# A change to a kernel

A Trainium2 kernel in Tile for eight cores. Each change is traced through the code before it is run; then its result is given, and at the end why.

## The inputs

From the reference program:

~~~python
D_MODEL = 1024
BATCH = 1
SEQ = 512
DEPTH = 1
LRU_HEADS = 8
LRU_BLOCK = D_MODEL // 8
D_LRU = LRU_HEADS * LRU_BLOCK
CONV_GROUPS = 4
D_CONV = CONV_GROUPS * (D_MODEL // 8)
D_MIX = D_LRU + D_CONV
D_IN = 2 * D_LRU + 3 * D_CONV
IN_SPLITS = (D_LRU, 2 * D_LRU, 2 * D_LRU + D_CONV, 2 * D_LRU + 2 * D_CONV)
LRU_CONV_W = 4
LRU_PADS = ((LRU_CONV_W - 1, 0), (0, LRU_CONV_W - 1))
LRU_C = 8.0
SHORT_CONV_W = 3
PEER_HEADS = 8
PEER_QDIM = 256
PEER_HALF = PEER_QDIM // 2
N_KEYS = 128
N_EXPERTS = N_KEYS * N_KEYS
PEER_TOPK = 16
PEER_CHUNK = 128
LN_EPS = 1e-5
RMS_EPS = 1e-6
ALPHA = (2.0 * DEPTH) ** 0.25
BETA = (8.0 * DEPTH) ** -0.25
kernel_name = "hymba_griffin_shortconv_peer_encoder_block"
_drawn_inputs = setup_float32
def setup_float32(seed: int = 0) -> dict:
    key = jax.random.key(0)
    ks = jax.random.split(key, 28)
    f32 = jnp.float32
    L = DEPTH
    def nrm(k, shape, scale):
        return jax.random.normal(k, shape, f32) * scale
    a0 = jax.random.uniform(ks[10], (L, 2, D_LRU), f32, minval=0.9, maxval=0.999)
    p = a0 ** (1.0 / LRU_C)
    lam = jnp.log(p) - jnp.log1p(-p)
    return {
        "x": nrm(ks[0], (BATCH, SEQ, D_MODEL), 1.0),
        "ln_emb_g": 1.0 + nrm(ks[1], (D_MODEL,), 0.02),
        "ln_emb_b": nrm(ks[2], (D_MODEL,), 0.02),
        "w_in": nrm(ks[3], (L, D_MODEL, D_IN), D_MODEL ** -0.5),
        "lru_conv_w": nrm(ks[4], (L, 2, LRU_CONV_W, D_LRU), LRU_CONV_W ** -0.5),
        "lru_conv_b": nrm(ks[5], (L, 2, D_LRU), 0.01),
        "lru_wa": nrm(ks[6], (L, 2, LRU_HEADS, LRU_BLOCK, LRU_BLOCK), LRU_BLOCK ** -0.5),
        "lru_ba": nrm(ks[7], (L, 2, D_LRU), 0.01),
        "lru_wx": nrm(ks[8], (L, 2, LRU_HEADS, LRU_BLOCK, LRU_BLOCK), LRU_BLOCK ** -0.5),
        "lru_bx": nrm(ks[9], (L, 2, D_LRU), 0.01),
        "lru_lambda": lam,
        "conv_w": nrm(ks[11], (L, SHORT_CONV_W, D_CONV), SHORT_CONV_W ** -0.5),
        "norm_lru_g": 1.0 + nrm(ks[12], (L, D_LRU), 0.02),
        "norm_conv_g": 1.0 + nrm(ks[13], (L, D_CONV), 0.02),
        "w_out": nrm(ks[14], (L, D_MIX, D_MODEL), BETA * D_MIX ** -0.5),
        "ln1_g": 1.0 + nrm(ks[15], (L, D_MODEL), 0.02),
        "ln1_b": nrm(ks[16], (L, D_MODEL), 0.02),
        "peer_wq": nrm(ks[17], (L, D_MODEL, PEER_HEADS * PEER_QDIM), D_MODEL ** -0.5),
        "peer_k1": nrm(ks[18], (L, N_KEYS, PEER_HALF), PEER_HALF ** -0.5),
        "peer_k2": nrm(ks[19], (L, N_KEYS, PEER_HALF), PEER_HALF ** -0.5),
        "peer_u": nrm(ks[20], (L, N_EXPERTS, D_MODEL), D_MODEL ** -0.5),
        "peer_v": nrm(ks[21], (L, N_EXPERTS, D_MODEL), BETA),
        "ln2_g": 1.0 + nrm(ks[22], (L, D_MODEL), 0.02),
        "ln2_b": nrm(ks[23], (L, D_MODEL), 0.02),
    }
def setup_float32(seed=0):
    import zlib
    import numpy as np
    out = dict(_drawn_inputs(seed))
    spreads = {}
    factors = {'lru_ba': 20.279, 'lru_bx': 6.741, 'norm_conv_g': 2.694, 'ln2_g': 7.967, 'ln2_b': 8.217}
    for name, (base, spread) in spreads.items():
        noise = np.random.default_rng([zlib.crc32(name.encode()), seed]).standard_normal(out[name].shape)
        drawn = base * np.exp(spread * noise) if base else spread * noise
        out[name] = __import__('jax').numpy.asarray(drawn.astype(out[name].dtype))
    for name, factor in factors.items():
        out[name] = (out[name] * factor).astype(out[name].dtype)
    return out
def setup_inputs():
    return {k: jnp.asarray(v).astype(jnp.bfloat16) for k, v in setup_float32(0).items()}
~~~

## The kernel

This version passes the check below.

~~~python
from contextlib import ExitStack
import concourse.bass as bass
import concourse.tile as tile
from concourse import mybir
from concourse.masks import make_identity
AF = mybir.ActivationFunctionType
ALU = mybir.AluOpType
AX = mybir.AxisListType
F32 = mybir.dt.float32
BF = mybir.dt.bfloat16
I32 = mybir.dt.int32
FH = mybir.dt.float16
U32 = mybir.dt.uint32
ALPHA = 2.0 ** 0.25
GROUPS = [list(range(8))]
C8 = ("core_a", "core_b", "hbm")
NEG = -3.0e38
def input_shard_spec():
    return {
        "lru_wa": (None, None, C8, None, None),
        "lru_wx": (None, None, C8, None, None),
        "lru_conv_w": (None, None, None, C8),
        "lru_conv_b": (None, None, C8),
        "lru_ba": (None, None, C8),
        "lru_bx": (None, None, C8),
        "lru_lambda": (None, None, C8),
        "conv_w": (None, None, C8),
        "norm_lru_g": (None, C8),
        "norm_conv_g": (None, C8),
        "peer_u": (None, C8, None),
        "peer_v": (None, C8, None),
    }
def kernel(tc, ins, outs):
    nc = tc.nc
    out = outs[0]
    V, A, P, T = nc.vector, nc.scalar, nc.gpsimd, nc.tensor
    pid = nc.sync.partition_id()
    D = nc.sync.dma_start
    es = ExitStack()
    es.enter_context(tc.manual_schedule())
    P0 = es.enter_context(tc.sbuf_pool(name="p0", bufs=1))
    PS = es.enter_context(tc.psum_pool(name="ps", bufs=2))
    def mm(name):
        return PS.tile([128, 512], F32, name=name, tag="mm", bufs=4)
    def sm(name):
        return PS.tile([128, 512], F32, name=name, tag="sm", bufs=2)
    def tp(name, dt=BF):
        return PS.tile([128, 1024], dt, name=name, tag="tp", bufs=2)
    identf = P0.tile([128, 128], F32, name="identf")
    identb = P0.tile([128, 128], BF, name="identb")
    onesf = P0.tile([128, 128], F32, name="onesf")
    onesb = P0.tile([128, 1], BF, name="onesb")
    identh = P0.tile([128, 128], FH, name="identh")
    sel64 = P0.tile([128, 64], BF, name="sel64")
    f64 = P0.tile([128, 64], F32, name="f64")
    f32_ = P0.tile([128, 32], F32, name="f32")
    f16 = P0.tile([128, 16], F32, name="f16")
    pair2 = P0.tile([128, 2, 64], F32, name="pair2")
    pair4 = P0.tile([128, 4, 32], F32, name="pair4")
    sel32 = P0.tile([128, 32], BF, name="sel32")
    iotaI = P0.tile([128, 128], I32, name="iotaI")
    iota16 = P0.tile([128, 16], BF, name="iota16")
    hmask = P0.tile([128, 2], BF, name="hmask")
    yr = P0.tile([128, 8, 64], FH, name="yr")
    ycr = P0.tile([64, 8, 64], FH, name="ycr")
    str_ = P0.tile([128, 8, 2], F32, name="str")
    H1T = P0.tile([128, 8, 8, 64], FH, name="H1T")
    UT = P0.tile([128, 16, 8, 128], BF, name="UT")
    h1 = P0.tile([128, 512], F32, name="h1")
    hT = P0.tile([128, 8, 64], FH, name="hT")
    h1c = P0.tile([128, 4, 256], F32, name="h1c")
    g2 = P0.tile([128, 256], BF, name="g2")
    b2 = P0.tile([128, 256], BF, name="b2")
    kk = P0.tile([128, 2, 128], BF, name="kk")
    kT = P0.tile([128, 2, 128], BF, name="kT")
    rq = es.enter_context(tc.sbuf_pool(name="wqp", bufs=1, side="right"))
    wq = rq.tile([128, 8, 2048], BF, name="wq")
    wqf = wq[:].rearrange("p a c -> p (a c)")
    rs = ExitStack()
    W = rs.enter_context(tc.sbuf_pool(name="wp", bufs=1, side="right"))
    g1 = W.tile([128, 512], BF, name="g1")
    b1 = W.tile([128, 512], BF, name="b1")
    wol = W.tile([128, 8, 1024], BF, name="wol")
    woc = W.tile([64, 8, 1024], BF, name="woc")
    hres = W.tile([128, 512], F32, name="hres")
    e1 = ExitStack()
    E = e1.enter_context(tc.sbuf_pool(name="early", bufs=1))
    make_identity(nc, identf[:])
    V.tensor_copy(identb[:], identf[:])
    zt = P0.tile([128, 512], BF, name="zt")
    V.memset(zt[:], 0.0)
    VG = E.tile([16, 128], BF, name="VG")
    VR = E.tile([21, 128], BF, name="VR")
    xt = E.tile([128, 4, 1024], BF, name="xt")
    win = E.tile([128, 8, 448], BF, name="win")
    wiv = ins["w_in"][0].rearrange("(a p) c -> p a c", p=128)
    def x_load(i):
        D(out=xt[:, i, :], in_=ins["x"][0, i * 128:(i + 1) * 128, :])
    V.memset(VR[:], 0.0)
    vrl = [
        (VR[0:8, :], ins["lru_conv_w"][0].rearrange("d k c -> (d k) c")),
        (VR[8:10, :], ins["lru_conv_b"][0]),
        (VR[14:16, :], ins["lru_lambda"][0]),
        (VR[10:12, :], ins["lru_ba"][0]),
        (VR[12:14, :], ins["lru_bx"][0]),
        (VR[16:17, :], ins["norm_lru_g"][:, :]),
        (VR[17:20, 0:64], ins["conv_w"][0]),
        (VR[20:21, 0:64], ins["norm_conv_g"][:, :]),
    ]
    for o, i_ in vrl:
        nc.gpsimd.dma_start(out=o, in_=i_)
    D(out=VG[0:8, :], in_=ins["ln_emb_g"][:].rearrange("(r c) -> r c", r=8))
    x_load(0)
    D(out=VG[8:16, :], in_=ins["ln_emb_b"][:].rearrange("(r c) -> r c", r=8))
    for i in range(1, 4):
        x_load(i)
    D(out=win[:, :, 0:128], in_=wiv[:, :, bass.ds(pid * 128, 128)])
    wa = E.tile([128, 2, 128], BF, name="wa")
    wx = E.tile([128, 2, 128], BF, name="wx")
    D(out=wa[:], in_=ins["lru_wa"][0].rearrange("d h i j -> i (d h) j"))
    for n, off in enumerate((2560, 3072)):
        D(out=win[:, :, 256 + n * 64:320 + n * 64], in_=wiv[:, :, bass.ds(pid * 64 + off, 64)])
    D(out=wx[:], in_=ins["lru_wx"][0].rearrange("d h i j -> i (d h) j"))
    D(out=win[:, :, 128:256], in_=wiv[:, :, bass.ds(pid * 128 + 1024, 128)])
    D(out=win[:, :, 384:448], in_=wiv[:, :, bass.ds(pid * 64 + 2048, 64)])
    def bcast(t, ap, q):
        n = 1024 // q
        D(out=t[:], in_=ap.rearrange("(q c) -> q c", q=q).unsqueeze(1).to_broadcast([q, 128 // q, n]))
    un = [UT[:, j].rearrange("p a b -> p (a b)") for j in range(16)]
    def u_load(j):
        D(out=un[j], in_=ins["peer_u"][0, j * 128:(j + 1) * 128, :])
    def u_tile(j, eng):
        ps = tp("ups")
        for dt in range(8):
            T.transpose(ps[:, dt * 128:(dt + 1) * 128], un[j][:, dt * 128:(dt + 1) * 128], identb[:])
        src = ps[:].rearrange("p (a b) -> p a b", a=8)
        if eng is A:
            A.copy(UT[:, j, :, :], src)
        else:
            V.tensor_copy(UT[:, j, :, :], src)
    xo = E.tile([128, 512], BF, name="xo")
    g0 = E.tile([128, 512], BF, name="g0")
    b0 = E.tile([128, 512], BF, name="b0")
    for n in range(2):
        D(out=xo[n * 64:(n + 1) * 64, :], in_=ins["x"][0, bass.ds(pid * 64, 64), n * 512:(n + 1) * 512])
    bcast(g0, ins["ln_emb_g"][:], 2)
    bcast(b0, ins["ln_emb_b"][:], 2)
    for j in range(4):
        u_load(j)
    D(out=kk[:, 0, :], in_=ins["peer_k1"][0])
    D(out=kk[:, 1, :], in_=ins["peer_k2"][0])
    D(out=woc[:], in_=ins["w_out"][0, 1024:1536, :].rearrange("(r p) d -> p r d", p=64))
    for n in range(2):
        D(out=wol[:, n * 4:(n + 1) * 4, :],
          in_=ins["w_out"][0, n * 512:(n + 1) * 512, :].rearrange("(r p) d -> p r d", p=128))
    wqv = ins["peer_wq"][0].rearrange("(a p) c -> p a c", p=128)
    def q_cols(t, dt, n):
        return t[:, dt, :].rearrange("p (g n c) -> p g n c", g=2, n=2)[:, :, n, :]
    def q_load(dt, n):
        D(out=q_cols(wq[:], dt, n), in_=q_cols(wqv, dt, n))
    V.memset(onesf[:], 1.0)
    V.memset(onesb[:], 1.0)
    P.iota(iotaI[:], [[1, 128]], base=0, channel_multiplier=0)
    P.iota(iota16[:], [[1, 16]], base=0, channel_multiplier=0, allow_small_or_imprecise_dtypes=True)
    P.memset(h1c[:], 0.0)
    eps = P0.tile([128, 2], F32, name="eps")
    V.memset(eps[:, 0:1], 1e-5)
    V.memset(eps[:, 1:2], 1e-6)
    warm = P0.tile([128, 2], F32, name="warm")
    V.memset(warm[:], 1.0)
    A.activation(warm[:, 0:1], warm[:, 1:2], AF.Sqrt)
    V.tensor_tensor(f64[:], identf[:, 0:64], identf[:, 64:128], ALU.add)
    V.tensor_tensor(f32_[:], f64[:, 0:32], f64[:, 32:64], ALU.add)
    V.tensor_tensor(f16[:], f32_[:, 0:16], f32_[:, 16:32], ALU.add)
    V.tensor_copy(sel64[:], f64[:])
    V.tensor_copy(identh[:], identf[:])
    V.memset(sel32[:], 0.0)
    V.tensor_copy(sel32[:, 0:16], f16[:])
    V.tensor_scalar(pair2[:], f64[:].unsqueeze(1).to_broadcast([128, 2, 64]), 0.5, None, ALU.mult)
    V.tensor_scalar(pair4[:], f32_[:].unsqueeze(1).to_broadcast([128, 4, 32]), 0.25, None, ALU.mult)
    V.memset(hmask[:], 0.0)
    V.memset(hmask[0:64, 0:1], 1.0)
    V.memset(hmask[64:128, 1:2], 1.0)
    def ln_moments(pool, src, name):
        st = pool.tile([128, 6], F32, name=name + "s")
        V.bn_stats(st[:], src)
        m = pool.tile([128, 2], F32, name=name + "m")
        V.bn_aggr(m[:], st[:])
        V.scalar_tensor_tensor(m[:, 1:2], m[:, 0:1], m[:, 0:1], m[:, 1:2], ALU.mult, ALU.add)
        return m
    def ln_var(pool, m, pair, name):
        ps = sm(name + "p")
        T.matmul(ps[:, 0:2], pair[:].rearrange("p a b -> p (a b)"), m[:], start=True, stop=True)
        r = pool.tile([128, 4], F32, name=name + "r")
        V.tensor_copy(r[:, 0:2], ps[:, 0:2])
        V.scalar_tensor_tensor(r[:, 2:3], r[:, 0:1], r[:, 0:1], r[:, 1:2], ALU.mult, ALU.subtract)
        A.activation(r[:, 2:3], r[:, 2:3], AF.Sqrt, scale=-1.0, bias=eps[:, 0:1])
        return r
    def ln_rstd(r):
        V.reciprocal(r[:, 3:4], r[:, 2:3])
        return r[:, 0:1], r[:, 3:4]
    def ln_finish(pool, m, pair, name):
        return ln_rstd(ln_var(pool, m, pair, name))
    def ln_stats(pool, src, pair, name):
        return ln_finish(pool, ln_moments(pool, src, name), pair, name)
    def busy(n):
        ps = sm("busy")
        for _ in range(n):
            T.matmul(ps[:], identb[:], zt[:], start=True, stop=True)
    ones2 = E.tile([5, 128], BF, name="ones2")
    V.memset(ones2[:], 0.0)
    V.memset(ones2[0:2, :], 1.0)
    GB = E.tile([128, 8, 5], BF, name="GB")
    gb16 = E.tile([128, 8], BF, name="gb16")
    V.memset(GB[:], 0.0)
    wg = E.tile([128, 8, 448], BF, name="wg")
    def wscale(c0, n):
        P.tensor_tensor(wg[:, :, c0:c0 + n], win[:, :, c0:c0 + n],
                        gb16[:].unsqueeze(2).to_broadcast([128, 8, n]), ALU.mult)
    mv = E.tile([128, 4, 2], F32, name="mv")
    xT = E.tile([128, 8, 512], BF, name="xT")
    busy(5)
    for i in range(4):
        ps = tp("xps")
        for dt in range(8):
            T.transpose(ps[:, dt * 128:(dt + 1) * 128], xt[:, i, dt * 128:(dt + 1) * 128], identb[:])
        A.copy(xT[:, :, i * 128:(i + 1) * 128], ps[:].rearrange("p (a b) -> p a b", a=8))
        st = E.tile([128, 2, 6], F32, name="st", bufs=2)
        for s in range(2):
            V.bn_stats(st[:, s, :], xt[:, i, s * 512:(s + 1) * 512])
        V.bn_aggr(mv[:, i, :], st[:])
        if i == 0:
            vps = PS.tile([128, 1024], BF, name="vps", tag="sm", bufs=2)
            T.transpose(vps[:, 0:16], VG[:], identb[0:16, 0:16])
            V.tensor_scalar(GB[:, :, 2], vps[:, 0:8], -1.0, None, ALU.mult)
            V.tensor_scalar(GB[:, :, 3], vps[:, 0:8], -1.0, None, ALU.mult)
            V.tensor_copy(GB[:, :, 4], vps[:, 8:16])
            V.tensor_copy(gb16[:], vps[:, 0:8])
        if i == 1:
            busy(1)
    wscale(0, 128)
    wscale(256, 128)
    vps2 = PS.tile([128, 1024], BF, name="vps2", tag="sm", bufs=2)
    T.transpose(vps2[:, 0:21], VR[:], identb[0:21, 0:21])
    std = E.tile([128, 4], F32, name="std")
    A.activation(std[:], mv[:, :, 1], AF.Sqrt, bias=eps[:, 0:1])
    VC = E.tile([128, 21], F32, name="VC")
    hb = E.tile([128, 4], F32, name="hb")
    dw = E.tile([128, 8, 128], BF, name="dw")
    dwc = E.tile([64, 3, 64], BF, name="dwc")
    def col(i, n=128):
        return VC[0:n, i:i + 1]
    def dwk(k0, k1):
        for k in range(k0, k1):
            V.tensor_scalar(dw[:, k, :], identb[:], col(k), None, ALU.mult)
    st5 = E.tile([128, 4, 5], BF, name="st5")
    V.tensor_copy(VC[:], vps2[:, 0:21])
    V.tensor_copy(st5[:, :, 2], mv[:, :, 0])
    V.tensor_tensor(st5[:, :, 3], mv[:, :, 0], st5[:, :, 2], ALU.subtract)
    rstd = E.tile([128, 4], F32, name="rstd")
    V.reciprocal(rstd[:], std[:])
    V.tensor_copy(st5[:, :, 0], rstd[:])
    V.tensor_copy(st5[:, :, 4], std[:])
    V.tensor_tensor(st5[:, :, 1], rstd[:], st5[:, :, 0], ALU.subtract)
    dwk(0, 2)
    CB = E.tile([5, 448], BF, name="CB")
    rowsb = E.tile([5, 512], BF, name="rowsb")
    Rb = E.tile([128, 512], F32, name="Rb")
    def cproj(c0, n):
        ps = sm("cps")
        for dt in range(8):
            T.matmul(ps[0:5, 0:n], GB[:, dt, :], win[:, dt, c0:c0 + n], start=dt == 0, stop=dt == 7)
        return ps
    def cstore(ps, c0, n):
        A.copy(CB[:, c0:c0 + n], ps[0:5, 0:n])
    def zmore(ps, c0, n, d0, d1=8):
        for dt in range(d0, d1):
            T.matmul(ps[0:n, :], wg[:, dt, c0:c0 + n], xT[:, dt, :], start=dt == 0, stop=False)
    def zbegin(c0, n, name, d1=8):
        ps = mm(name)
        zmore(ps, c0, n, 0, d1)
        return ps
    def zend(ps, c0, n):
        T.matmul(ps[0:n, :], CB[:, c0:c0 + n], rowsb[:], start=False, stop=True)
        return ps
    cstore(cproj(0, 128), 0, 128)
    cps = cproj(256, 128)
    zx = zbegin(0, 128, "zx", 5)
    rps = tp("rps")
    for i in range(4):
        T.transpose(rps[0:5, i * 128:(i + 1) * 128], st5[:, i, :], identb[:])
    zmore(zx, 0, 128, 5)
    V.tensor_copy(rowsb[:], rps[0:5, 0:512])
    cstore(cps, 256, 128)
    spl = E.tile([128, 2], F32, name="spl")
    A.activation(spl[:], VC[:, 14:16], AF.Softplus, scale=-1.0)
    c4 = E.tile([128, 2], F32, name="c4")
    Rps = mm("Rps")
    T.matmul(Rps[:], ones2[:], rowsb[:], start=True, stop=True)
    zend(zx, 0, 128)
    A.copy(Rb[:], Rps[:])
    cpg = cproj(128, 128)
    cpb = cproj(384, 64)
    A.activation(warm[:, 0:1], warm[:, 1:2], AF.Exp)
    dwk(2, 4)
    V.tensor_scalar(hb[:], VC[:, 10:14], 0.5, None, ALU.mult)
    col1 = tc.collective(replica_groups=GROUPS, shared_outs=[yr[:], ycr[:], str_[:], H1T[:]], sems=4)
    cc = col1.__enter__()
    sy, sc_, sst, sh = cc.sems
    xrp = E.tile([128, 518], FH, name="xrp")
    P.memset(xrp[:, 0:3], 0.0)
    P.memset(xrp[:, 515:518], 0.0)
    V.tensor_tensor(xrp[:, 3:515], zx[:], Rb[:], ALU.mult)
    dwk(4, 8)
    V.tensor_copy(CB[:, 128:256], cpg[0:5, 0:128])
    V.tensor_copy(CB[:, 384:448], cpb[0:5, 0:64])
    V.tensor_scalar(c4[:], spl[:], -4.0, None, ALU.mult)
    R2 = E.tile([64, 512], F32, name="R2")
    wscale(128, 128)
    wscale(384, 64)
    P.tensor_tensor(R2[:], Rb[0:64, :], Rb[0:64, :], ALU.mult)
    for k in range(3):
        P.tensor_scalar(dwc[:, k, :], identb[0:64, 0:64], col(17 + k, 64), None, ALU.mult)
    pp = E.tile([64, 514], FH, name="pp")[:]
    P.memset(pp[:, 0:1], 0.0)
    P.memset(pp[:, 513:514], 0.0)
    xc = E.tile([128, 2, 512], FH, name="xc")
    pcv = []
    for d in range(2):
        ps = mm("cv")
        for k in range(4):
            o = k + 3 * d
            T.matmul(ps[:], dw[:, d * 4 + k, :], xrp[:, o:o + 512], start=k == 0, stop=k == 3)
        pcv.append(ps)
    A.activation(xc[:, 0, :], pcv[0][:], AF.Identity, bias=col(8))
    V.tensor_scalar(xc[:, 1, :], pcv[1][:], col(9), None, ALU.add)
    xtf = xt[:].rearrange("p a b -> p (a b)")
    th = xtf[:, 0:2048].bitcast(F32).rearrange("p (k t) -> p k t", k=2)
    uu = xtf[:, 2048:3072].bitcast(FH).rearrange("p (k t) -> p k t", k=2)
    ah = xtf[:, 3072:4096].bitcast(FH).rearrange("p (k t) -> p k t", k=2)
    aa = E.tile([128, 2, 512], F32, name="aa")
    a2 = E.tile([128, 2, 512], F32, name="a2")
    hh = E.tile([128, 2, 512], FH, name="hh")
    cxs = E.tile([64, 512], F32, name="cxs")
    pri = []
    for w_, n in ((wa, "r"), (wx, "i")):
        for d in range(2):
            ps = mm("r" + n)
            T.matmul(ps[:], w_[:, d, :], xc[:, d, :], start=True, stop=True)
            pri.append(ps)
    for d in range(2):
        A.activation(th[:, d, :], pri[d][:], AF.Tanh, scale=0.5, bias=hb[:, d:d + 1])
        A.activation(aa[:, d, :], th[:, d, :], AF.Exp, scale=c4[:, d:d + 1], bias=c4[:, d:d + 1])
        V.scalar_tensor_tensor(a2[:, d, :], aa[:, d, :], -0.25, aa[:, d, :], ALU.mult, ALU.mult)
        V.tensor_scalar(a2[:, d, :], a2[:, d, :], 0.25, 1e-30, ALU.add, ALU.max)
    for d in range(2):
        A.activation(uu[:, d, :], pri[2 + d][:], AF.Tanh, scale=0.5, bias=hb[:, 2 + d:3 + d])
        V.scalar_tensor_tensor(uu[:, d, :], uu[:, d, :], 1.0, xc[:, d, :], ALU.add, ALU.mult)
    zcx = zend(zbegin(256, 128, "zcx"), 256, 128)
    zg_ = zend(zbegin(128, 128, "zg"), 128, 128)
    zcb = zend(zbegin(384, 64, "zcb"), 384, 64)
    zg = E.tile([128, 512], F32, name="zg")
    gl = E.tile([128, 512], FH, name="gl")
    zcs = E.tile([64, 512], F32, name="zcs")
    A.copy(cxs[:], zcx[64:128, :])
    A.activation(warm[:, 0:1], warm[:, 1:2], AF.Sqrt)
    for d in range(2):
        A.activation(ah[:, d, :], a2[:, d, :], AF.Sqrt)
    V.tensor_tensor(cxs[:], zcx[0:64, :], cxs[:], ALU.mult)
    P.tensor_tensor(pp[:, 1:513], cxs[:], R2[:], ALU.mult)
    A.copy(zg[:], zg_[:])
    P.tensor_tensor(zg[:], zg[:], Rb[:], ALU.mult)
    A.activation(warm[:, 0:1], warm[:, 1:2], AF.Gelu_apprx_tanh)
    A.activation(gl[:], zg[:], AF.Gelu_apprx_tanh)
    A.copy(zcs[:], zcb[0:64, :])
    P.tensor_tensor(zcs[:], zcs[:], Rb[0:64, :], ALU.mult)
    u_tile(0, A)
    kps = tp("kps")
    for i in range(2):
        T.transpose(kps[:, i * 128:(i + 1) * 128], kk[:, i, :], identb[:])
    A.copy(kT[:], kps[:, 0:256].rearrange("p (a b) -> p a b", a=2))
    pcc = mm("pcc")
    for k in range(3):
        T.matmul(pcc[0:64, :], dwc[:, k, :], pp[:, k:k + 512], start=k == 0, stop=k == 2)
    busy(2)
    V.tensor_tensor(uu[:, 0, :], uu[:, 0, :], ah[:, 0, :], ALU.mult)
    V.tensor_tensor_scan(hh[:, 0, :], aa[:, 0, :], uu[:, 0, :], 0.0, ALU.mult, ALU.add)
    V.tensor_tensor(uu[:, 1, :], uu[:, 1, :], ah[:, 1, :], ALU.mult)
    V.tensor_tensor_scan(hh[:, 1, ::-1], aa[:, 1, ::-1], uu[:, 1, ::-1], 0.0, ALU.mult, ALU.add)
    ycs = E.tile([64, 8, 64], FH, name="ycs")
    ycq = E.tile([64, 512], BF, name="ycq")
    yl = E.tile([128, 512], FH, name="yl")
    yc = E.tile([64, 512], FH, name="yc")
    ys = E.tile([128, 8, 64], FH, name="ys")
    ysq = E.tile([128, 512], BF, name="ysq")
    V.tensor_tensor(yl[:], hh[:, 0, :], hh[:, 1, :], ALU.add)
    V.tensor_tensor(yl[:], yl[:], gl[:], ALU.mult)
    V.tensor_scalar(ys[:].rearrange("p a b -> p (a b)"), yl[:], col(16), None, ALU.mult)
    inc_y = cc.remote_dma_broadcast_einops(yr[:], ys[:], remote_sem=sy, rearrange="R p S f -> S p R f")
    A.activation(ysq[:], yl[:], AF.Square)
    V.tensor_tensor(yc[:], pcc[0:64, :], zcs[:], ALU.mult)
    V.tensor_scalar(ycs[:].rearrange("p a b -> p (a b)"), yc[:], col(20, 64), None, ALU.mult)
    inc_c = cc.remote_dma_broadcast_einops(ycr[:], ycs[:], remote_sem=sc_, rearrange="R p S f -> S p R f")
    sps = sm("sps")
    for n in range(2):
        o = sps[n * 64:(n + 1) * 64, :]
        for j in range(8):
            T.matmul(o[:, 2 * j:2 * j + 1], ysq[:, j * 64:(j + 1) * 64], onesb[:], start=True, stop=True)
    A.activation(ycq[:], yc[:], AF.Square)
    A.activation(warm[:, 0:1], warm[:, 1:2], AF.Sqrt)
    busy(2)
    for n in range(2):
        o = sps[n * 64:(n + 1) * 64, :]
        for j in range(8):
            T.matmul(o[:, 2 * j + 1:2 * j + 2], ycq[:, j * 64:(j + 1) * 64], onesb[0:64, :], start=True, stop=True)
    sts = E.tile([128, 8, 2], F32, name="sts")
    V.tensor_copy(sts[:], sps[:, 0:16].rearrange("p (a b) -> p a b", a=8))
    inc_s = cc.remote_dma_broadcast_einops(str_[:], sts[:], remote_sem=sst, rearrange="R p S f -> S p R f")
    P.memset(un[4][:, 0:1], 0.0)
    cc.wait_inc(sy, inc_y, acquire=[yr[:]])
    cc.wait_inc(sc_, inc_c, acquire=[ycr[:]])
    cc.wait_inc(sst, inc_s, acquire=[str_[:]])
    mu0, rr0 = ln_stats(E, xo[:], pair2, "l0")
    busy(3)
    V.scalar_tensor_tensor(hres[:], xo[:], mu0, g0[:], ALU.subtract, ALU.mult)
    V.scalar_tensor_tensor(hres[:], hres[:], rr0, b0[:], ALU.mult, ALU.add)
    V.tensor_scalar(hres[:], hres[:], ALPHA, None, ALU.mult)
    e1.close()
    L = es.enter_context(tc.sbuf_pool(name="late", bufs=1, reuse_waits="tile"))
    ACTT = L.tile([128, 16, 512], BF, name="ACTT")
    Gr = L.tile([128, 4, 8, 256], BF, name="Gr")
    VV = L.tile([128, 16, 1024], BF, name="VV")
    iota = L.tile([128, 128, 16], BF, name="iota")
    bcast(g1, ins["ln1_g"][0], 2)
    bcast(b1, ins["ln1_b"][0], 2)
    for j in range(4, 6):
        u_load(j)
    for dt in range(8):
        q_load(dt, 0)
    for dt in range(8):
        q_load(dt, 1)
    pl = mm("pl")
    pc = mm("pc")
    for r in range(8):
        for n in range(2):
            T.matmul(pl[n * 64:(n + 1) * 64, :], yr[:, r, :], wol[:, r, n * 512:(n + 1) * 512], start=r == 0, stop=r == 7)
    for r in range(8):
        for n in range(2):
            T.matmul(pc[n * 64:(n + 1) * 64, :], ycr[:, r, :], woc[:, r, n * 512:(n + 1) * 512], start=r == 0, stop=r == 7)
    st2 = W.tile([128, 2], F32, name="st2")
    V.tensor_reduce(st2[:], str_[:].rearrange("p r k -> p k r"), AX.X, ALU.add)
    A.activation(st2[:, 0:1], st2[:, 0:1], AF.Sqrt, scale=1.0 / 1024, bias=eps[:, 1:2])
    A.activation(st2[:, 1:2], st2[:, 1:2], AF.Sqrt, scale=1.0 / 512, bias=eps[:, 1:2])
    rms = W.tile([128, 2], F32, name="rms")
    V.reciprocal(rms[:], st2[:])
    pre = W.tile([128, 512], F32, name="pre")
    V.scalar_tensor_tensor(pre[:], pl[:], rms[:, 0:1], hres[:], ALU.mult, ALU.add)
    V.scalar_tensor_tensor(pre[:], pc[:], rms[:, 1:2], pre[:], ALU.mult, ALU.add)
    u_tile(1, A)
    u_tile(2, A)
    r1 = ln_var(W, ln_moments(W, pre[:], "l1"), pair2, "l1")
    u_tile(3, A)
    busy(5)
    mu, rr = ln_rstd(r1)
    V.scalar_tensor_tensor(h1[:], pre[:], mu, g1[:], ALU.subtract, ALU.mult)
    hi = W.tile([128, 512], FH, name="hi")
    V.scalar_tensor_tensor(hi[:], h1[:], rr, b1[:], ALU.mult, ALU.add)
    V.scalar_tensor_tensor(h1[:], h1[:], rr, b1[:], ALU.mult, ALU.add)
    ps = tp("hps", FH)
    for k in range(4):
        T.transpose(ps[:, k * 128:(k + 1) * 128], hi[:, k * 128:(k + 1) * 128], identh[:])
    A.copy(hT[:].rearrange("p (n k) t -> p k n t", n=2),
           ps[:, 0:512].rearrange("p (k n t) -> p k n t", k=4, n=2))
    inc = cc.remote_dma_broadcast_einops(H1T[:], hT[:], remote_sem=sh, repeat="R p a b -> S p R a b")
    P.memset(un[6][:, 0:1], 0.0)
    cc.wait_inc(sh, inc, acquire=[H1T[:]])
    col1.__exit__(None, None, None)
    P.iota(iota[:], [[1, 128], [0, 16]], base=0, channel_multiplier=0, allow_small_or_imprecise_dtypes=True)
    def v_load(q):
        D(out=VV[:, q * 2:(q + 1) * 2, :],
          in_=ins["peer_v"][0, q * 256:(q + 1) * 256, :].rearrange("(a p) d -> p a d", p=128))
    for j in range(6, 16):
        u_load(j)
    for q in range(8):
        v_load(q)
    for q in range(4):
        for ch in range(4):
            o = (q // 2) * 64 + ch * 16
            D(out=h1c[q * 32:q * 32 + 16, ch, :], in_=h1[o:o + 16, (q % 2) * 256:(q % 2) * 256 + 256])
    bcast(g2, ins["ln2_g"][0], 4)
    bcast(b2, ins["ln2_b"][0], 4)
    rs.close()
    M = es.enter_context(tc.sbuf_pool(name="mid", bufs=1, side="right", reuse_waits="tile"))
    Yr = M.tile([128, 4, 1024], BF, name="Yr")
    FIN = M.tile([128, 4, 8, 256], BF, name="FIN")
    qh = M.tile([128, 1024], FH, name="qh")
    S = M.tile([128, 8, 128], F32, name="S")
    vv = M.tile([128, 8, 16], F32, name="vv")
    ii = M.tile([128, 8, 16], I32, name="ii")
    i_f = M.tile([128, 8, 16], BF, name="i_f")
    cd = M.tile([128, 4, 112], F32, name="cd")
    tv = M.tile([128, 4, 16], F32, name="tv")
    def q_part(qp, b):
        h4, hf = b // 2, b % 2
        for hg in range(2):
            o = ((b % 4) * 2 + hg) * 64
            c = (hg * 4 + h4) * 256 + hf * 128
            for dt in range(8):
                T.matmul(qp[:, o:o + 64], wq[:, dt, c:c + 128], hT[:, dt, :], start=dt == 0, stop=dt == 7)
    def q_out(qp, n):
        A.copy(qh[:, n * 512:(n + 1) * 512], qp[:])
    def scores(n):
        ps = mm("sc")
        for b in range(4):
            o = (n * 4 + b) * 128
            T.matmul(ps[:, b * 128:(b + 1) * 128], qh[:, o:o + 128], kT[:, b % 2, :], start=True, stop=True)
        V.scalar_tensor_tensor(S[:, n * 4:(n + 1) * 4, :].bitcast(I32),
                               ps[:].rearrange("p (a b) -> p a b", a=4).bitcast(I32), -128,
                               iotaI[:].unsqueeze(1).to_broadcast([128, 4, 128]), ALU.bitwise_and, ALU.bitwise_or)
    def topk1(n):
        for b in range(n * 4, n * 4 + 4):
            V.max(vv[:, b, 0:8], S[:, b, :])
            V.match_replace(S[:, b, :], vv[:, b, 0:8], S[:, b, :], NEG)
            V.max(vv[:, b, 8:16], S[:, b, :])
    def topk2(n):
        hs = slice(n * 2, n * 2 + 2)
        v1, v2 = vv[:, n * 4:n * 4 + 4:2, :], vv[:, n * 4 + 1:n * 4 + 4:2, :]
        V.tensor_tensor(cd[:, hs, 0:64].rearrange("p h (a b) -> p h a b", a=4),
                        v1[:, :, 0:4].unsqueeze(3).to_broadcast([128, 2, 4, 16]),
                        v2.unsqueeze(2).to_broadcast([128, 2, 4, 16]), ALU.add)
        V.tensor_tensor(cd[:, hs, 64:112].rearrange("p h (a b) -> p h a b", a=12),
                        v1[:, :, 4:16].unsqueeze(3).to_broadcast([128, 2, 12, 4]),
                        v2[:, :, 0:4].unsqueeze(2).to_broadcast([128, 2, 12, 4]), ALU.add)
        V.scalar_tensor_tensor(cd[:, hs, :].bitcast(I32), cd[:, hs, :].bitcast(I32), -128,
                               iotaI[:, 0:112].unsqueeze(1).to_broadcast([128, 2, 112]),
                               ALU.bitwise_and, ALU.bitwise_or)
        for h in range(n * 2, n * 2 + 2):
            V.max(tv[:, h, 0:8], cd[:, h, :])
            V.match_replace(cd[:, h, :], tv[:, h, 0:8], cd[:, h, :], NEG)
            V.max(tv[:, h, 8:16], cd[:, h, :])
    q0 = mm("q0")
    for b in range(4):
        q_part(q0, b)
    q_out(q0, 0)
    A.activation(warm[:, 0:1], warm[:, 1:2], AF.Gelu)
    col2 = tc.collective(replica_groups=GROUPS, shared_outs=[Gr[:], Yr[:], FIN[:]], sems=12)
    cc = col2.__enter__()
    sems = cc.sems
    def act(j, parts=()):
        ps = mm("ac")
        for dt in range(8):
            T.matmul(ps[:].rearrange("p (r t) -> p r t", r=8), UT[:, j, dt, :], H1T[:, :, dt, :],
                     start=dt == 0, stop=dt == 7)
            if dt % 4 == 3 and len(parts) > dt // 4:
                parts[dt // 4]()
        A.activation(ACTT[:, j, :], ps[:], AF.Gelu)
    u_tile(4, A)
    q1 = mm("q1")
    for b in range(4, 8):
        q_part(q1, b)
    q_out(q1, 1)
    scores(0)
    topk1(0)
    topk2(0)
    u_tile(5, A)
    act(0)
    scores(1)
    topk1(1)
    topk2(1)
    for j in range(1, 4):
        act(j)
    u_tile(6, A)
    act(4)
    u_tile(7, A)
    act(5)
    for j in range(8, 10):
        u_tile(j, A)
    act(6)
    V.tensor_scalar(ii[:], vv[:].bitcast(I32), 127, None, ALU.bitwise_and)
    V.tensor_copy(i_f[:], ii[:])
    val = M.tile([128, 3, 64], BF, name="val")
    ex = M.tile([128, 4, 16], F32, name="ex")
    V.tensor_tensor(ex[:], tv[:], tv[:, :, 0:1].to_broadcast([128, 4, 16]), ALU.subtract)
    A.activation(ex[:], ex[:], AF.Exp)
    pos_ = M.tile([128, 64], I32, name="pos")
    pos = pos_[:]
    V.tensor_scalar(pos, tv[:].rearrange("p h k -> p (h k)").bitcast(I32), 127, None, ALU.bitwise_and)
    s4 = M.tile([128, 64], I32, name="s4")
    s2_ = M.tile([128, 64], I32, name="s2")
    am = M.tile([128, 64], BF, name="am")
    bm = M.tile([128, 64], I32, name="bm")
    bmf = M.tile([128, 64], BF, name="bmf")
    V.tensor_scalar(s4[:], pos, 4, None, ALU.arith_shift_right)
    V.tensor_scalar(s2_[:], pos, 2, None, ALU.arith_shift_right)
    V.scalar_tensor_tensor(am[:], s2_[:], -12.0, s4[:], ALU.add, ALU.max)
    V.tensor_scalar(bm[:], pos, 64.0, 12.0, ALU.is_lt, ALU.mult)
    V.scalar_tensor_tensor(bm[:], bm[:], 3, pos, ALU.bitwise_or, ALU.bitwise_and)
    V.tensor_copy(bmf[:], bm[:])
    for w, (src, off) in enumerate(((am, 0), (bmf, 1))):
        eq = S[:].rearrange("p b k -> p (b k)").bitcast(BF)[:, w * 1024:w * 1024 + 1024].rearrange(
            "p (h k a) -> p h k a", h=4, k=16)
        V.tensor_tensor(eq, src[:].rearrange("p (h k) -> p h k", h=4).unsqueeze(3).to_broadcast([128, 4, 16, 16]),
                        iota16[:].unsqueeze(1).unsqueeze(1).to_broadcast([128, 4, 16, 16]), ALU.is_equal)
        V.tensor_tensor(eq, eq, i_f[:, off::2, :].unsqueeze(2).to_broadcast([128, 4, 16, 16]), ALU.mult)
        with nc.allow_low_precision(reason="sum with a single nonzero term, an integer below 128"):
            V.tensor_reduce(val[:, w, :].rearrange("p (h k) -> p h k", h=4), eq, AX.X, ALU.add)
    zz = M.tile([128, 4], F32, name="zz")
    V.tensor_reduce(zz[:], ex[:], AX.X, ALU.add)
    V.reciprocal(zz[:], zz[:])
    V.tensor_tensor(val[:, 2, :].rearrange("p (h k) -> p h k", h=4), ex[:],
                    zz[:].unsqueeze(2).to_broadcast([128, 4, 16]), ALU.mult)
    pad = M.tile([128, 3, 2, 64], BF, name="pad")
    V.tensor_tensor(pad[:], val[:].unsqueeze(2).to_broadcast([128, 3, 2, 64]),
                    hmask[:].unsqueeze(1).unsqueeze(3).to_broadcast([128, 3, 2, 64]), ALU.mult)
    for j in range(7, 10):
        u_tile(j + 3, A)
        act(j)
    for j in range(13, 16):
        u_tile(j, A)
    ips = sm("ips")
    for q in range(3):
        T.matmul(ips[:, q * 64:(q + 1) * 64], pad[:, q, :, :].rearrange("p a b -> p (a b)"), sel64[:], start=True, stop=True)
    ID = M.tile([128, 3, 64], BF, name="ID")
    V.tensor_copy(ID[:], ips[:, 0:192].rearrange("p (a b) -> p a b", a=3))
    def wqv_(o):
        return wqf[:, o * 2048:(o + 1) * 2048]
    onehot = {}
    def hot(ch):
        o1 = wqv_(ch % 2).rearrange("p (i t) -> p i t", t=16)
        o2 = wqv_(2 + ch % 2).rearrange("p (i t) -> p i t", t=16)
        ts = slice(ch * 16, (ch + 1) * 16)
        def bc(q):
            return ID[:, q, ts].unsqueeze(1).to_broadcast([128, 128, 16])
        V.tensor_tensor(o1, iota[:], bc(0), ALU.is_equal)
        V.tensor_tensor(o2, iota[:], bc(1), ALU.is_equal)
        V.tensor_tensor(o1, o1, bc(2), ALU.mult)
        onehot[ch] = (o1, o2)
    def gate_part(ch, t4):
        def run():
            o1, o2 = onehot[ch]
            gs = wqv_(4 + ch % 2).rearrange("p (c i t) -> p c i t", c=8, i=16)
            ps = sm("gp")
            for t in range(4):
                tt = t4 * 4 + t
                T.matmul(ps[:, t * 128:(t + 1) * 128], o2[:, :, tt], o1[:, :, tt], start=True, stop=True)
            A.copy(gs[:, :, :, t4 * 4:t4 * 4 + 4].rearrange("p c i t -> p t (c i)"),
                   ps[:].rearrange("p (t c) -> p t c", t=4))
        return run
    def gsend(ch):
        gs = wqv_(4 + ch % 2).rearrange("p (c f) -> p c f", c=8)
        return cc.remote_dma_broadcast_einops(Gr[:, ch, :, :], gs, remote_sem=sems[ch], rearrange="R p S f -> S p R f")
    def gwait(ch, inc):
        cc.wait_inc(sems[ch], inc, acquire=[Gr[:, ch, :, :]])
    gas = {}
    def gact(ch, half):
        if half == 0:
            gas[ch] = wqv_(6 + ch % 2).rearrange("p (j r t) -> p j r t", j=16, r=8)
        js = slice(half * 8, half * 8 + 8)
        V.tensor_tensor(gas[ch][:, js], Gr[:, ch, :, :].rearrange("p r (j t) -> p j r t", j=16)[:, js],
                        ACTT[:].rearrange("p j (r t) -> p j r t", r=8)[:, js, :, ch * 16:(ch + 1) * 16], ALU.mult)
    hot(0)
    hot(1)
    act(10, [gate_part(0, 0), gate_part(0, 1)])
    act(11, [gate_part(0, 2), gate_part(0, 3)])
    gi = [gsend(0)]
    hot(2)
    act(12, [gate_part(1, 0), gate_part(1, 1)])
    act(13, [gate_part(1, 2), gate_part(1, 3)])
    gi.append(gsend(1))
    gwait(0, gi[0])
    gact(0, 0)
    hot(3)
    act(14)
    act(15)
    gact(0, 1)
    A.activation(warm[:, 0:1], warm[:, 1:2], AF.Sqrt)
    fin_inc = {}
    def vpart(ch, py, j0, j1):
        ga = gas[ch]
        for j in range(j0, j1):
            for n in range(2):
                T.matmul(py[n][:], ga[:, j, :, :].rearrange("p r t -> p (r t)"), VV[:, j, n * 512:(n + 1) * 512],
                         start=j == 0, stop=j == 15)
    def vsend(ch, py):
        yo = wqv_(ch % 2)[:, 0:1024]
        A.copy(yo[:, 0:512], py[0][:])
        V.tensor_copy(yo[:, 512:1024], py[1][:])
        return cc.remote_dma_broadcast_einops(Yr[:, ch, :], yo, remote_sem=sems[4 + ch],
                                              rearrange="R (S p) f -> S (R p) f")
    x2t = {}
    def ln2a(ch):
        pf = sm("pf")
        for q in range(4):
            T.matmul(pf[q * 32:(q + 1) * 32, 0:256], sel32[:], Yr[:, ch, q * 256:(q + 1) * 256], start=True, stop=True)
        x2 = M.tile([128, 256], F32, name="x2", bufs=2)
        V.scalar_tensor_tensor(x2[:], h1c[:, ch, :], ALPHA, pf[:, 0:256], ALU.mult, ALU.add)
        x2t[ch] = (x2, ln_moments(M, x2[:], f"l2{ch}"))
    def ln2b(ch):
        x2, m = x2t[ch]
        mu, rr = ln_finish(M, m, pair4, f"l2{ch}")
        V.scalar_tensor_tensor(x2[:], x2[:], mu, g2[:], ALU.subtract, ALU.mult)
        fo = M.tile([128, 256], BF, name="fo", bufs=2)
        V.scalar_tensor_tensor(fo[:], x2[:], rr, b2[:], ALU.mult, ALU.add)
        fin_inc[ch] = cc.remote_dma_broadcast_einops(FIN[:, ch, :, :], fo[:], remote_sem=sems[8 + ch],
                                                     repeat="R p f -> S p R f")
    ov = out[0].rearrange("(r c t) (q d) -> c q t r d", r=8, c=4, q=4)
    def store(ch):
        cc.wait_inc(sems[8 + ch], fin_inc[ch], acquire=[FIN[:, ch, :, :]])
        for q in range(4):
            D(out=ov[ch, q], in_=FIN[q * 32:q * 32 + 16, ch, :, :])
    for ch in range(4):
        py = [mm("y0"), mm("y1")]
        if ch == 0:
            for k in range(2):
                for t4 in range(4):
                    vpart(ch, py, k * 4 + t4, k * 4 + t4 + 1)
                    gate_part(2 + k, t4)()
                gi.append(gsend(2 + k))
                gwait(1 + k, gi[1 + k])
            vpart(ch, py, 8, 10)
        else:
            vpart(ch, py, 0, 5)
        if ch > 0:
            cc.wait_inc(sems[3 + ch], yinc, acquire=[Yr[:, ch - 1, :]])
            ln2a(ch - 1)
        if ch > 0:
            vpart(ch, py, 5, 10)
            ln2b(ch - 1)
        if ch < 3:
            gact(ch + 1, 0)
            gact(ch + 1, 1)
        vpart(ch, py, 10, 16)
        if ch == 0:
            gwait(3, gi[3])
        yinc = vsend(ch, py)
        if ch > 0:
            store(ch - 1)
    cc.wait_inc(sems[7], yinc, acquire=[Yr[:, 3, :]])
    ln2a(3)
    ln2b(3)
    store(3)
    col2.__exit__(None, None, None)
    es.close()
~~~

## The check

Each version is built for the chip and then run in the instruction-level simulator with its race detector on. The run must end, and the outputs must be finite and agree with the reference within bounds. A version can fail by a data race, a semaphore race, a deadlock, NaN or inf, wrong values, a read of memory that it has not written, or a refusal by the build. The simulator fills memory that was never written with NaN and refuses most reads of bytes that still belong to an earlier tile. Tile gives a tile its slot at its first write; tiles of one tag take their slots in the order in which the code first writes them, while other ready work may be reordered; a deadlock over slots is found when the kernel is built. The race detector takes semaphore waits and drains, with what follows from them, as order. Queue order serves between TensorE's matmuls and transposes, except in the row-tile case below; on another engine it does not order a compute instruction's write after an earlier compute instruction's read, whatever the distance. It also counts as data races, when nothing orders them, two engines on one PSUM bank and 32-partition quadrant, reads included; two matmuls from different row tiles of one tiling mode into one bank and quadrant; and two Pool instructions in which different Q7 cores both read or both write the same 16 partitions, the cores being counted from each operand's start partition. A wait on an engine's compute instruction covers its earlier compute instructions. Most reads of SBUF or PSUM bytes last written under another tensor's name are refused, padding included.

## Change 1, to the kernel above

~~~diff
--- before.py
+++ after.py
@@ -90,31 +90,33 @@
     zt = P0.tile([128, 512], BF, name="zt")
     V.memset(zt[:], 0.0)
     VG = E.tile([16, 128], BF, name="VG")
-    VR = E.tile([21, 128], BF, name="VR")
+    VR = E.tile([12, 128], BF, name="VR")
+    VS = E.tile([9, 128], BF, name="VS")
     xt = E.tile([128, 4, 1024], BF, name="xt")
     win = E.tile([128, 8, 448], BF, name="win")
     wiv = ins["w_in"][0].rearrange("(a p) c -> p a c", p=128)
     def x_load(i):
         D(out=xt[:, i, :], in_=ins["x"][0, i * 128:(i + 1) * 128, :])
-    V.memset(VR[:], 0.0)
+    V.memset(VS[:], 0.0)
     vrl = [
         (VR[0:8, :], ins["lru_conv_w"][0].rearrange("d k c -> (d k) c")),
         (VR[8:10, :], ins["lru_conv_b"][0]),
-        (VR[14:16, :], ins["lru_lambda"][0]),
-        (VR[10:12, :], ins["lru_ba"][0]),
-        (VR[12:14, :], ins["lru_bx"][0]),
-        (VR[16:17, :], ins["norm_lru_g"][:, :]),
-        (VR[17:20, 0:64], ins["conv_w"][0]),
-        (VR[20:21, 0:64], ins["norm_conv_g"][:, :]),
+        (VR[10:12, :], ins["lru_lambda"][0]),
+        (VS[0:2, :], ins["lru_ba"][0]),
+        (VS[2:4, :], ins["lru_bx"][0]),
+        (VS[4:5, :], ins["norm_lru_g"][:, :]),
+        (VS[5:8, 0:64], ins["conv_w"][0]),
+        (VS[8:9, 0:64], ins["norm_conv_g"][:, :]),
     ]
     for o, i_ in vrl:
         nc.gpsimd.dma_start(out=o, in_=i_)
     D(out=VG[0:8, :], in_=ins["ln_emb_g"][:].rearrange("(r c) -> r c", r=8))
     x_load(0)
     D(out=VG[8:16, :], in_=ins["ln_emb_b"][:].rearrange("(r c) -> r c", r=8))
-    for i in range(1, 4):
-        x_load(i)
+    x_load(1)
     D(out=win[:, :, 0:128], in_=wiv[:, :, bass.ds(pid * 128, 128)])
+    x_load(2)
+    x_load(3)
     wa = E.tile([128, 2, 128], BF, name="wa")
     wx = E.tile([128, 2, 128], BF, name="wx")
     D(out=wa[:], in_=ins["lru_wa"][0].rearrange("d h i j -> i (d h) j"))
@@ -160,9 +162,6 @@
         D(out=q_cols(wq[:], dt, n), in_=q_cols(wqv, dt, n))
     V.memset(onesf[:], 1.0)
     V.memset(onesb[:], 1.0)
-    P.iota(iotaI[:], [[1, 128]], base=0, channel_multiplier=0)
-    P.iota(iota16[:], [[1, 16]], base=0, channel_multiplier=0, allow_small_or_imprecise_dtypes=True)
-    P.memset(h1c[:], 0.0)
     eps = P0.tile([128, 2], F32, name="eps")
     V.memset(eps[:, 0:1], 1e-5)
     V.memset(eps[:, 1:2], 1e-6)
@@ -191,14 +190,14 @@
     def ln_var(pool, m, pair, name):
         ps = sm(name + "p")
         T.matmul(ps[:, 0:2], pair[:].rearrange("p a b -> p (a b)"), m[:], start=True, stop=True)
-        r = pool.tile([128, 4], F32, name=name + "r")
-        V.tensor_copy(r[:, 0:2], ps[:, 0:2])
-        V.scalar_tensor_tensor(r[:, 2:3], r[:, 0:1], r[:, 0:1], r[:, 1:2], ALU.mult, ALU.subtract)
-        A.activation(r[:, 2:3], r[:, 2:3], AF.Sqrt, scale=-1.0, bias=eps[:, 0:1])
-        return r
-    def ln_rstd(r):
-        V.reciprocal(r[:, 3:4], r[:, 2:3])
-        return r[:, 0:1], r[:, 3:4]
+        r = pool.tile([128, 2], F32, name=name + "r")
+        V.tensor_scalar(r[:, 0:1], ps[:, 0:1], ps[:, 0:1], ps[:, 1:2], ALU.mult, ALU.subtract)
+        A.activation(r[:, 0:1], r[:, 0:1], AF.Sqrt, scale=-1.0, bias=eps[:, 0:1])
+        return ps[:, 0:1], r
+    def ln_rstd(mr):
+        mu, r = mr
+        V.reciprocal(r[:, 1:2], r[:, 0:1])
+        return mu, r[:, 1:2]
     def ln_finish(pool, m, pair, name):
         return ln_rstd(ln_var(pool, m, pair, name))
     def ln_stats(pool, src, pair, name):
@@ -236,12 +235,10 @@
             V.tensor_scalar(GB[:, :, 3], vps[:, 0:8], -1.0, None, ALU.mult)
             V.tensor_copy(GB[:, :, 4], vps[:, 8:16])
             V.tensor_copy(gb16[:], vps[:, 0:8])
-        if i == 1:
-            busy(1)
     wscale(0, 128)
     wscale(256, 128)
     vps2 = PS.tile([128, 1024], BF, name="vps2", tag="sm", bufs=2)
-    T.transpose(vps2[:, 0:21], VR[:], identb[0:21, 0:21])
+    T.transpose(vps2[:, 0:12], VR[:], identb[0:12, 0:12])
     std = E.tile([128, 4], F32, name="std")
     A.activation(std[:], mv[:, :, 1], AF.Sqrt, bias=eps[:, 0:1])
     VC = E.tile([128, 21], F32, name="VC")
@@ -254,7 +251,7 @@
         for k in range(k0, k1):
             V.tensor_scalar(dw[:, k, :], identb[:], col(k), None, ALU.mult)
     st5 = E.tile([128, 4, 5], BF, name="st5")
-    V.tensor_copy(VC[:], vps2[:, 0:21])
+    V.tensor_copy(VC[:, 0:12], vps2[:, 0:12])
     V.tensor_copy(st5[:, :, 2], mv[:, :, 0])
     V.tensor_tensor(st5[:, :, 3], mv[:, :, 0], st5[:, :, 2], ALU.subtract)
     rstd = E.tile([128, 4], F32, name="rstd")
@@ -293,7 +290,7 @@
     V.tensor_copy(rowsb[:], rps[0:5, 0:512])
     cstore(cps, 256, 128)
     spl = E.tile([128, 2], F32, name="spl")
-    A.activation(spl[:], VC[:, 14:16], AF.Softplus, scale=-1.0)
+    A.activation(spl[:], VC[:, 10:12], AF.Softplus, scale=-1.0)
     c4 = E.tile([128, 2], F32, name="c4")
     Rps = mm("Rps")
     T.matmul(Rps[:], ones2[:], rowsb[:], start=True, stop=True)
@@ -303,25 +300,30 @@
     cpb = cproj(384, 64)
     A.activation(warm[:, 0:1], warm[:, 1:2], AF.Exp)
     dwk(2, 4)
-    V.tensor_scalar(hb[:], VC[:, 10:14], 0.5, None, ALU.mult)
+    vps3 = PS.tile([128, 1024], BF, name="vps3", tag="sm", bufs=2)
+    T.transpose(vps3[:, 0:9], VS[:], identb[0:9, 0:9])
     col1 = tc.collective(replica_groups=GROUPS, shared_outs=[yr[:], ycr[:], str_[:], H1T[:]], sems=4)
     cc = col1.__enter__()
     sy, sc_, sst, sh = cc.sems
     xrp = E.tile([128, 518], FH, name="xrp")
+    P.iota(iotaI[:], [[1, 128]], base=0, channel_multiplier=0)
+    P.iota(iota16[:], [[1, 16]], base=0, channel_multiplier=0, allow_small_or_imprecise_dtypes=True)
     P.memset(xrp[:, 0:3], 0.0)
     P.memset(xrp[:, 515:518], 0.0)
     V.tensor_tensor(xrp[:, 3:515], zx[:], Rb[:], ALU.mult)
     dwk(4, 8)
     V.tensor_copy(CB[:, 128:256], cpg[0:5, 0:128])
     V.tensor_copy(CB[:, 384:448], cpb[0:5, 0:64])
+    V.tensor_copy(VC[:, 12:21], vps3[:, 0:9])
+    V.tensor_scalar(hb[:], VC[:, 12:16], 0.5, None, ALU.mult)
     V.tensor_scalar(c4[:], spl[:], -4.0, None, ALU.mult)
     R2 = E.tile([64, 512], F32, name="R2")
     wscale(128, 128)
     wscale(384, 64)
     P.tensor_tensor(R2[:], Rb[0:64, :], Rb[0:64, :], ALU.mult)
+    pp = E.tile([64, 514], FH, name="pp")[:]
     for k in range(3):
         P.tensor_scalar(dwc[:, k, :], identb[0:64, 0:64], col(17 + k, 64), None, ALU.mult)
-    pp = E.tile([64, 514], FH, name="pp")[:]
     P.memset(pp[:, 0:1], 0.0)
     P.memset(pp[:, 513:514], 0.0)
     xc = E.tile([128, 2, 512], FH, name="xc")
@@ -348,6 +350,7 @@
             ps = mm("r" + n)
             T.matmul(ps[:], w_[:, d, :], xc[:, d, :], start=True, stop=True)
             pri.append(ps)
+    m0 = ln_moments(E, xo[:], "l0")
     for d in range(2):
         A.activation(th[:, d, :], pri[d][:], AF.Tanh, scale=0.5, bias=hb[:, d:d + 1])
         A.activation(aa[:, d, :], th[:, d, :], AF.Exp, scale=c4[:, d:d + 1], bias=c4[:, d:d + 1])
@@ -368,6 +371,9 @@
         A.activation(ah[:, d, :], a2[:, d, :], AF.Sqrt)
     V.tensor_tensor(cxs[:], zcx[0:64, :], cxs[:], ALU.mult)
     P.tensor_tensor(pp[:, 1:513], cxs[:], R2[:], ALU.mult)
+    r0 = ln_var(E, m0, pair2, "l0")
+    mu0 = E.tile([128, 1], F32, name="mu0")
+    V.tensor_copy(mu0[:], r0[0])
     A.copy(zg[:], zg_[:])
     P.tensor_tensor(zg[:], zg[:], Rb[:], ALU.mult)
     A.activation(warm[:, 0:1], warm[:, 1:2], AF.Gelu_apprx_tanh)
@@ -416,13 +422,14 @@
     sts = E.tile([128, 8, 2], F32, name="sts")
     V.tensor_copy(sts[:], sps[:, 0:16].rearrange("p (a b) -> p a b", a=8))
     inc_s = cc.remote_dma_broadcast_einops(str_[:], sts[:], remote_sem=sst, rearrange="R p S f -> S p R f")
+    P.memset(h1c[:], 0.0)
     P.memset(un[4][:, 0:1], 0.0)
     cc.wait_inc(sy, inc_y, acquire=[yr[:]])
     cc.wait_inc(sc_, inc_c, acquire=[ycr[:]])
     cc.wait_inc(sst, inc_s, acquire=[str_[:]])
-    mu0, rr0 = ln_stats(E, xo[:], pair2, "l0")
+    rr0 = ln_rstd(r0)[1]
     busy(3)
-    V.scalar_tensor_tensor(hres[:], xo[:], mu0, g0[:], ALU.subtract, ALU.mult)
+    V.scalar_tensor_tensor(hres[:], xo[:], mu0[:], g0[:], ALU.subtract, ALU.mult)
     V.scalar_tensor_tensor(hres[:], hres[:], rr0, b0[:], ALU.mult, ALU.add)
     V.tensor_scalar(hres[:], hres[:], ALPHA, None, ALU.mult)
     e1.close()
@@ -461,8 +468,8 @@
     r1 = ln_var(W, ln_moments(W, pre[:], "l1"), pair2, "l1")
     u_tile(3, A)
     busy(5)
+    V.scalar_tensor_tensor(h1[:], pre[:], r1[0], g1[:], ALU.subtract, ALU.mult)
     mu, rr = ln_rstd(r1)
-    V.scalar_tensor_tensor(h1[:], pre[:], mu, g1[:], ALU.subtract, ALU.mult)
     hi = W.tile([128, 512], FH, name="hi")
     V.scalar_tensor_tensor(hi[:], h1[:], rr, b1[:], ALU.mult, ALU.add)
     V.scalar_tensor_tensor(h1[:], h1[:], rr, b1[:], ALU.mult, ALU.add)
@@ -612,11 +619,10 @@
     pad = M.tile([128, 3, 2, 64], BF, name="pad")
     V.tensor_tensor(pad[:], val[:].unsqueeze(2).to_broadcast([128, 3, 2, 64]),
                     hmask[:].unsqueeze(1).unsqueeze(3).to_broadcast([128, 3, 2, 64]), ALU.mult)
-    for j in range(7, 10):
+    for j in range(7, 9):
         u_tile(j + 3, A)
         act(j)
-    for j in range(13, 16):
-        u_tile(j, A)
+    u_tile(12, A)
     ips = sm("ips")
     for q in range(3):
         T.matmul(ips[:, q * 64:(q + 1) * 64], pad[:, q, :, :].rearrange("p a b -> p (a b)"), sel64[:], start=True, stop=True)
@@ -660,6 +666,9 @@
                         ACTT[:].rearrange("p j (r t) -> p j r t", r=8)[:, js, :, ch * 16:(ch + 1) * 16], ALU.mult)
     hot(0)
     hot(1)
+    act(9)
+    for j in range(13, 16):
+        u_tile(j, A)
     act(10, [gate_part(0, 0), gate_part(0, 1)])
     act(11, [gate_part(0, 2), gate_part(0, 3)])
     gi = [gsend(0)]
~~~

### Trace

1. The diff, hunk by hunk.
 - `VR` shrinks from 21 to 12 rows. `VS` [9,128] is new and takes the memset; five loads go to `VS`, and lambda moves to VR rows 10:12.
 - `x_load(2)` and `x_load(3)` follow the first `win` load.
 - Both iotas move behind `col1.__enter__()`, and `P.memset(h1c[:])` moves behind the third broadcast.
 - `ln_var` reads PSUM directly, shrinks `r` to [128,2] and returns `ps[:, 0:1]`; `ln_rstd` follows.
 - `busy(1)` goes (tag sm).
 - `vps2` carries 12 columns; a new `vps3` (tag sm) carries 9. VC is written in two parts, and `hb`, `spl` change columns.
 - `m0`, `r0` and `mu0` are computed earlier.
 - The first `h1` operation takes its mean from PSUM.
 - `act(9)` and `u_tile(13..15)` move behind `hot(1)`.

2. Is every byte of VR written, now that its memset is gone? The conv weights give 2·4 = 8 rows, the conv bias rows 8:10 and lambda rows 10:12, each 128 columns wide after sharding by eight. All 12×128 are covered. In VS, rows 5:9 receive 64 columns only, and `V.memset(VS[:], 0.0)` supplies the other half. The memset and the loads overlap within one tile, so Tile orders them.

3. Do the columns of VC still match? Columns 0:8 are taps, 8:10 conv bias, 10:12 lambda. Then `V.tensor_copy(VC[:, 12:21], vps3[:, 0:9])` puts ba in 12:14, bx in 14:16, norm_lru in 16, conv_w in 17:20 and norm_conv in 20. `hb` reads 12:16, `spl` reads 10:12, and `col(16)`, `col(17 + k, 64)` and `col(20, 64)` match. The readers of 12:21 (`hb`, `dwc`, `ys`, `ycs`) all stand after the second copy. The earlier readers `dwk` and `spl` touch only 0:12.

4. Is the nine-column transpose safe? The PSUM page of the Trainium skill says that a 2-byte transpose writes two slots per word and that an odd count zeroes the next half-word. From column 0 the nine elements land at their own addresses; the zero falls at column 9 of the same tile, which nobody reads. The identity is 9×9 and all dtypes are bf16.

5. Slots of tag sm, two buffers. The order is now busy(5), vps, vps2, cproj(0), cps, cpg, cpb, vps3.
 - vps2 takes the slot of busy(5), which has no reader.
 - cproj(0) needs vps released; its last reader is the `gb16` copy.
 - cps needs the `VC[:, 0:12]` copy.
 - cpg needs the first `cstore`, and cpb needs `cstore(cps, 256, 128)`.
 All of these readers stand earlier in the text.

6. vps3 differs: it needs the slot of cpg, whose reader `V.tensor_copy(CB[:, 128:256], cpg[0:5, 0:128])` is written after the transpose. Does that close a cycle? The tensor queue stops at the vps3 transpose until that copy. Ahead of the copy, Vector has `dwk(2, 4)`, the `xrp` product and `dwk(4, 8)`. The product needs zx, finished by `zend(zx, 0, 128)` before vps3, and Rb, whose source Rps was also written before. `dwk` needs VC 2:8 from the first copy. None needs a tensor instruction behind vps3, so Vector reaches the cpg copy and frees the slot. The VC copy from vps3 comes after it on Vector, and `dwc` on Pool later still. The dependency graph has no cycle. A slot is given at the first write while other ready work may be reordered. The body of `col1.__enter__()` between the two lines is not printed, nor is what `manual_schedule` does with a blocked first write; that stays the open risk.

7. The new variance operation: `V.tensor_scalar(r[:, 0:1], ps[:, 0:1], ps[:, 0:1], ps[:, 1:2], ALU.mult, ALU.subtract)`. Three PSUM operands look like too many. The PSUM page allows one PSUM tensor input and says that pointer scalars do not count; here one is a tensor and two are [P,1] scalars of one dtype. The value is mean² − E[x²]; `scale=-1.0` with bias eps gives the variance plus eps, as before. `r[:, 1:2]` then holds the reciprocal.

8. The mean now lives in PSUM. Is a bank overwritten or shared too early?
 - r0: `V.tensor_copy(mu0[:], r0[0])` follows at once, so the slot is free before sps takes it, two sm tiles later. `hres` reads mu0 and `r` from SBUF, both still within E.
 - r1: l1p holds one slot and `busy(5)` takes the other; `u_tile(3, A)` uses tp. The read `V.scalar_tensor_tensor(h1[:], pre[:], r1[0], ...)` meets no tensor write in its bank. The next sm tiles come after that read.
 - ln2b: the mean is read right after the reciprocal, with no sm tile between.
 The tensor inputs there are in SBUF, with only the scalar in PSUM.

9. Does the early layer-norm have its inputs? `xo` is loaded near the start and `pair2` and `eps` are set early. `ln_moments(E, xo[:], "l0")` stands before `ln_var`. The r0 square root sits on ScalarE after the `ah` square roots, and the reader of `rr0` waits on `r`.

10. Pool moves. `iotaI` is first read in `scores`, `iota16` in the one-hot sums; both stand far later. `h1c` is zeroed before `e1.close()`, and its DMA rows arrive after `col1.__exit__`, overlapping the memset in the same tile, so Tile orders them. The moved Pool operands all start at partition 0, so cores match.

11. `act` order. act(7) and act(8) run with transposes 10 and 11, then 12; act(9) uses tile 9, made before act(6). Tiles 13, 14 and 15 precede `act(13)` to `act(15)`, and tiles 10 to 12 precede their uses. `gact(0, 0)` needs ACTT 0:8, and `gact(0, 1)` follows act(15). `hot` overwrites wq, whose last reader q1 is done earlier in the text, and act(9) does not read wq.

12. Space: P0 57,078, wq 32,768, W about 39,976 and E about 72,472 bytes give about 202,300 against about 212,800. The growth is a few hundred bytes.

13. Weighing: values, columns, operand rules and bank lifetimes all come out consistent. The riskiest new access is the vps3 transpose written before its slot's reader; `V.tensor_copy(CB[:, 128:256], cpg[0:5, 0:128])`, depending only on earlier work, closes it unless the builder insists on textual order. The forecast is a pass, with a build-time slot deadlock as the alternative.

Verdict before the run: it passes the check (chance of passing: 75 in 100).

### Result

The version passed the check.

## Why change 1 passed

A near version deadlocked:

~~~text
concourse.bass_interp.DeadlockException: Deadlock detected!
Tile busy_562 (needed by I-563, InstMatmult from kernel.py::208) is waiting for a slot of tag 'sm' of pool 'ps' (bufs=2); all of that tag's slots are held by l0p_493, sps_543.
If the tiles on a line above must be live at the same time, raise bufs= for their tag or give some of them another tag.
Core 0, ins I-564, InstMatmult from kernel.py::208 deadlocked waiting for instruction I-563, InstMatmult from kernel.py::208 to start in instruction I-564
Core 0, ins I-565, InstMatmult from kernel.py::419 deadlocked waiting for instruction I-564, InstMatmult from kernel.py::208 to start in instruction I-565
[cut]
~~~

From that version to this one:

~~~diff
--- before.py
+++ after.py
@@ -373,4 +373,6 @@
     P.tensor_tensor(pp[:, 1:513], cxs[:], R2[:], ALU.mult)
     r0 = ln_var(E, m0, pair2, "l0")
+    mu0 = E.tile([128, 1], F32, name="mu0")
+    V.tensor_copy(mu0[:], r0[0])
     A.copy(zg[:], zg_[:])
     P.tensor_tensor(zg[:], zg[:], Rb[:], ALU.mult)
@@ -426,7 +428,7 @@
     cc.wait_inc(sc_, inc_c, acquire=[ycr[:]])
     cc.wait_inc(sst, inc_s, acquire=[str_[:]])
-    mu0, rr0 = ln_rstd(r0)
+    rr0 = ln_rstd(r0)[1]
     busy(3)
-    V.scalar_tensor_tensor(hres[:], xo[:], mu0, g0[:], ALU.subtract, ALU.mult)
+    V.scalar_tensor_tensor(hres[:], xo[:], mu0[:], g0[:], ALU.subtract, ALU.mult)
     V.scalar_tensor_tensor(hres[:], hres[:], rr0, b0[:], ALU.mult, ALU.add)
     V.tensor_scalar(hres[:], hres[:], ALPHA, None, ALU.mult)
~~~

The easiest place to break was the lifetime of the mean, which `ln_var` now returns as `ps[:, 0:1]`, a PSUM view on tag `sm` with two slots. `r0` is computed long before `hres` uses it, and four more `sm` tiles stand between: `busy(2)`, `sps`, a `busy(2)` between the two loops that write `sps`, and the `busy(3)` just before the `hres` line.

`V.tensor_copy(mu0[:], r0[0])` keeps it right. It is the last reader of that PSUM tile and needs nothing written later, so `sps` can take the freed slot and the second `busy(2)` the one left by the first.

The near version lacks that copy. Its `hres` line is the last reader of `l0p_493`. The message shows `busy_562` waiting while `l0p_493` and `sps_543` hold both slots, and I-565 from another line stuck behind the two busy matmuls I-563 and I-564. The hunk that starts at line 426 of the near version places line 419, seven lines up, at the matmul of the second `sps` loop, so the two busy matmuls are the second `busy(2)`. The `sps` slot needs `sts`, which needs that loop; the `hres` line comes after `sts` on VectorE. The cycle closes.

Tile frees a slot only after every access to its tile has run; the message names the tiles that hold the slots, and the stated check says that a slot deadlock is found at build.

On a chip. No chip run of this version is shown, and a pass in the simulator leaves that open.

The trace in hindsight. Step 8 decided it: it names the `mu0` copy and frees the slot before `sps`, "two sm tiles later", which recounts correctly as `busy(2)` and `sps`. It asked only whether a bank is overwritten or shared too early, and left out the `busy(2)` between the two `sps` loops, where a missing copy deadlocks. Step 13 ranked `vps3` as the riskiest access.

Step 12: "W about 39,976 and E about 72,472" recounts, unpadded, to 39,992 and 72,472: the W figure is 16 bytes short, the E figure is right, and the total of 202,310 is still about 202,300.

Step 6 left open the unprinted body of `col1.__enter__()` and how `manual_schedule` treats a blocked first write. The pass settles that the build accepts the `vps3` order here.

To carry over. When a helper starts returning a view of a PSUM tile instead of an SBUF copy and its call is moved earlier, list every later tile of that tag up to the view's last reader, including those between two write loops of another tile, and check that a slot is free for each.
